# A change to a kernel

A Trainium2 kernel in raw Bass. Each change is traced through the code before it is run; then its result is given, and at the end why.

## The inputs

From the reference program:

~~~python
D_MODEL = 1024
BATCH = 1
SEQ = 256
DEPTH = 2
F32 = jnp.float32
PLE_DIM = 256
EPS = 1e-6
NEG = -1e30
TINY = 1e-30
SSD_W = D_MODEL
SSD_HEAD_DIM = 64
SSD_H = SSD_W // SSD_HEAD_DIM
SSD_G = 2
SSD_HG = SSD_H // SSD_G
SSD_N = 128
SSD_CONV = 5
SSD_XBC = SSD_W + 2 * SSD_G * SSD_N
SSD_CHUNK = 64
HG_W = D_MODEL
HG_HEAD_DIM = 128
HG_H = HG_W // HG_HEAD_DIM
HG_CHUNK = 16
ML_W = D_MODEL
ML_HEAD_DIM = 128
ML_H = ML_W // ML_HEAD_DIM
ML_CHUNK = 64
N_BRANCH = 3
D_FF = 2816
FFN_CONV = 3
IN_SIZES = (SSD_W, SSD_XBC, 2 * SSD_H,
            HG_W, 2 * HG_W, HG_W, HG_W,
            ML_W, ML_W, ML_W, 2 * ML_H, 2 * ML_H, ML_W,
            N_BRANCH * D_MODEL)
N_IN = sum(IN_SIZES)
DEPTH_2 = 1
MIX_WIDTH = D_MODEL
ATTN_WIDTH = MIX_WIDTH // 2
POOL_WIDTH = MIX_WIDTH - ATTN_WIDTH
N_DIFF_HEADS = 4
DIFF_HEAD_DIM = ATTN_WIDTH // (2 * N_DIFF_HEADS)
DIFF_VALUE_DIM = 2 * DIFF_HEAD_DIM
ROT_DIM = DIFF_HEAD_DIM // 4
ROPE_THETA = 500000.0
Q_BLOCK = 128
TOP_K_IN_GROUP = 2
def setup_inputs(seed=0):
    out = dict(first_inputs(seed))
    for name, value in second_inputs(seed + 1).items():
        if name != "x":
            out[name + "_2"] = value
    return out
def setup_inputs(seed=0):
    import zlib
    import numpy as np
    out = dict(_drawn_inputs(seed))
    spreads = {}
    factors = {'ssd_d': 6.849,
     'ssd_norm_g': 3.826,
     'hg_lb_raw': 5.278,
     'hg_norm_g': 6.539,
     'ml_i_bias': 8.0,
     'ml_norm_g': 7.413,
     'norm_ffn_g': 2.998,
     'ffn_conv_b': 3.005,
     'norm1_g_2': 8.0,
     'lambda_q1_2': 8.0,
     'lambda_k1_2': 8.0,
     'lambda_q2_2': 3.501,
     'lambda_k2_2': 8.0,
     'subln_g_2': 8.0,
     'pool_scale_2': 4.29,
     'norm2_g_2': 6.824,
     'b_router_group_2': 8.0,
     'b_router_expert_2': 8.0,
     'final_g_2': 2.957}
    for name, (base, spread) in spreads.items():
        noise = np.random.default_rng([zlib.crc32(name.encode()), seed]).standard_normal(out[name].shape)
        drawn = base * np.exp(spread * noise) if base else spread * noise
        out[name] = jnp.asarray(drawn.astype(out[name].dtype))
    for name, factor in factors.items():
        out[name] = (out[name] * factor).astype(out[name].dtype)
    return out
~~~

## The kernel

This version passes the check below. Parts that the changes do not touch are left out, as marked.

~~~python
from contextlib import ExitStack
import numpy as np
import concourse.bass as bass
from concourse import mybir
F32 = mybir.dt.float32
U32 = mybir.dt.uint32
F32R = mybir.dt.float32r
I32 = mybir.dt.int32
ONE_BITS = 0x3F800000
ALU = mybir.AluOpType
ACT = mybir.ActivationFunctionType
AX_X = mybir.AxisListType.X
P = 128
D = 1024
S = 256
KC = D // P
T = S // P
DEPTH = 2
# ... lines 19 to 33 left out
GBANKS = 3
# ... lines 35 to 42 left out
UNITS = len(KINDS)
# ... lines 44 to 61 left out
    use, out = 0, {}
# ... lines 63 to 78 left out
USE, USES = bank_uses()
# ... lines 80 to 104 left out
GROUPS, PER_GROUP = 4, 8
EXPERTS = GROUPS * PER_GROUP
# ... lines 107 to 113 left out
ROUTER = WOUT2 + 4
MOE = ROUTER + 1
# ... lines 116 to 124 left out
SLOTS = 32
# ... lines 126 to 182 left out
    def __init__(self, sem, per_layer, credit=0):
        self.sem, self.per, self.credit = sem, per_layer, credit
    def at(self, lay, n):
        return lay * self.per + (self.credit + n)
class Steps:
    def __init__(self, eng, sem):
        self.eng, self.sem, self.n = eng, sem, 0
    def done(self, ins):
        ins.then_inc(self.sem, 1)
        self.n += 1
    def wait(self, back=0):
        self.eng.wait_ge(self.sem, self.n - back)
def program(nc, stream, par_d, con_d, x_d, par2_d, con2_d, out, upto=None):
    ctx = ExitStack()
    with ctx:
        def sb(name, shape, dt=F32):
            return ctx.enter_context(nc.sbuf_tensor(name, shape, dt))
        def sem(name):
            return ctx.enter_context(nc.semaphore(name))
        with nc.sbuf_tensor("ring", [P, RING, UNIT], F32) as ring, nc.sbuf_tensor("arena", [P, 130, S], F32) as arena:
            pass
        ring_r = sb("ring_r", [P, RING, UNIT], F32R)
        as_r, at = {}, 0
# ... lines 206 to 211 left out
        with nc.sbuf_tensor("u", [P, KC, S], F32) as u:
# ... lines 213 to 215 left out
        with nc.sbuf_tensor("place_of_parameters", [P, UNIT], F32) as par_place:
# ... lines 217 to 219 left out
        with nc.sbuf_tensor("place_of_rows", [P, UNIT], F32) as rows_place:
# ... lines 221 to 231 left out
        rstd = sb("rstd", [P, 2, 2, S])
        small = sb("small", [P, 256])
        rowt = sb("rowt", [EXPERTS, S])
        mod = sb("mod", [P, 80])
        eps = sb("eps", [P, 1])
        path = sb("path", [P, 1])
        def chunks(at, n):
            return arena[:, at:at + n, :]
# ... lines 240 to 244 left out
        def flat(at, n):
            return arena[:, at:at + n, :].rearrange("p c s -> p (c s)")
# ... lines 247 to 255 left out
        HID, FT, PLE, PLG = 8, (98, 100), 42, 50
# ... lines 257 to 263 left out
        PADA, PADB, EA, WA, WAT, RD = 28, 33, (38, 42), (46, 48), (50, 52), 54
        HIDE, UAGAIN, ROW = (0, 4), 8, 128
# ... lines 266 to 278 stand in the diff
        mtmp = arena[0:8, XTOK:XTOK + 6, :].rearrange("p (i d) s -> p i d s", d=2)
        rtmp = arena[0:96, XTOK + 6:XTOK + 8, :]
# ... lines 281 to 292 left out
        def high_at(n):
# ... lines 294 to 298 left out
                return WSCAN[i]
            i -= len(SCAN)
# ... lines 301 to 306 stand in the diff
            return chunks_r(at, 16).rearrange("p (d h) s -> p d (h s)", d=2)[:, :, 0:4 * S]
        def scan_u(k, n):
# ... lines 309 to 323 left out
        def p2(name, i=0, n=1):
            at = PAR2[name]
            return flat(PAR2_AT, 3)[:, at + i:at + i + n]
# ... lines 327 to 329 left out
        par_in, con_in, stored = sem("par_landed"), sem("ones_landed"), sem("stored")
# ... lines 331 to 334 left out
        unit_done = signal("unit_done", UNITS)
        freed = [signal(f"bank{i}_read", USES_PER_BANK) for i in range(GBANKS)]
        center = signal("center_taps_done", 6 + 22)
        sq_ready = signal("squares_ready", 8)
        ss_ready = signal("square_sums_ready", 2)
        rs_ready = signal("rstd_ready", 2)
        u_ready = signal("u_ready", 16)
        ur_ready = signal("u_scaled_by_rstd", 4)
# ... lines 343 to 420 left out
        h_new = signal("h_sums_ready", 4)
# ... lines 422 to 425 left out
        rope_mm, rope_ok = sem("rope_turned"), sem("rope_done")
        v2T, v2T_cp = sem("v2_transposed"), sem("v2_copied")
        sc_ok, sc_max, sc_exp, w2_ok = sem("scores_ready"), sem("score_maxima"), sem("score_exps"), sem("diff_weights_ready")
        w2T, w2T_cp, o2_ok = sem("diff_weights_transposed"), sem("diff_weights_copied"), sem("diff_sums")
        o2_sq, o2_ss, o2_rs, o2_fin = sem("diff_squares"), sem("diff_square_sums"), sem("diff_rstd"), sem("diff_out")
        pool_d, pool_mm, pool_fin = sem("pool_means"), sem("pool_products"), sem("pool_out")
        r_sh, r_exp, r_w, r_T, r_wT = (sem(f"route_{n}") for n in
                                             ("shifted", "exps", "weights", "transposed", "rows"))
        wb_mm, wb_free = sem("expert_row_spread"), sem("expert_up_read")
        e4_freed = sem("expert_bank3_read")
        gate_ok, hide_ok, y2_fin = sem("expert_gate"), sem("expert_hidden"), sem("x_final")
        utT, utT_cp = sem("u_transposed"), sem("u_by_token_copied")
# ... lines 438 to 442 left out
        ye_cp, wn_cp, s_sum = sem("slot_outputs_copied"), sem("slot_weights_copied"), sem("slots_summed")
        B2 = DEPTH * UNITS
        def done2(m):
            return unit_done.sem, B2 + m + 1
# ... lines 447 to 611 left out
        for at, n in enumerate(tail):
# ... lines 613 to 626 left out
        n_layers = DEPTH if second else 1
# ... lines 628 to 630 left out
        in_order = [m for k, n in sched for m in
                    ([n] if k in ("unit", "products") else [ADA1 + 2 * n, ADA1 + 2 * n + 1] if k == "ada" else [])]
# ... lines 633 to 643 stand in the diff
        @block.sync
        def _(sp):
            total = n_units if upto and not second else B2 + MOE
            sp.dma_start(con[:, 0:2 * P], con_d[:, 0:2 * P]).then_inc(con_in, 16)
            for n in range(RING):
                if n == 0:
                    sp.wait_ge(x_in[1], 16)
                part = KC * 96 if n == 0 else UNIT
                sp.dma_start(ring[:, n, 0:part], stream[n][:, 0:part]).then_inc(landed[n], 16)
            sp.dma_start(con[:, 2 * P:NKEPT], con_d[:, 2 * P:NKEPT]).then_inc(con_rest, 16)
            sp.dma_start(con_layers[:], con_d[:, NKEPT:NCON]).then_inc(con_rest, 16)
            looped = min(total, B2) // RING
            with sp.Fori(1, looped) as i:
                for r in range(RING):
                    sp.wait_ge(unit_done.sem, i * RING + (r - RING + 1))
                    sp.dma_start(ring[:, r, :], stream[i * RING + r]).then_inc(landed[r], 16)
            def expert_unit(n):
                sp.dma_start(e_slot(n), stream[B2 + MOE + n]).then_inc(e_sem(n), 16)
# ... lines 662 to 678 left out
            if second:
# ... lines 680 to 688 left out
                sp.wait_ge(*done2(ROUTER))
                expert_unit(18)
                sp.wait_ge(utT, 4)
                expert_unit(19)
                for n in range(PLACES, 2 * PLACES):
                    sp.wait_ge(*done2(MOE + n - PLACES))
                    sp.dma_start(e_slot(n), stream[B2 + MOE + n]).then_inc(e_sem(n), 16)
                again = PLACES + E_ONCE
                rounds, rest = divmod(EXPERTS * 6 - 2 * PLACES, ERING)
                with sp.Fori(1, rounds + 1) as i:
                    for r in range(ERING):
                        sp.wait_ge(unit_done.sem, i * ERING + (B2 + MOE + again + r - ERING + 1))
                        sp.dma_start(e_slot(again + r), stream[i * ERING + (B2 + MOE + again + r)]).then_inc(e_landed[r], 16)
                for r in range(rest):
                    n = again + (rounds + 1) * ERING + r
# ... lines 704 to 712 stand in the diff
            pool.dma_start(mod[:, 64:72], par2_d[:, PAR2["c"]:PAR2["c"] + 8]).then_inc(par2_in, 16)
            for lay in range(n_layers):
# ... lines 715 to 724 left out
                for k in range(SSD_H):
                    if k >= 4:
                        pool.wait_ge(arg_ok.sem, arg_ok.at(lay, k - 3))
                    pool.dma_start(flat(SPREAD[k % 4], 2), rows_d[k:k + 1].broadcast_to([P, 2 * S])).then_inc(bc_in[k % 4], 16)
# ... lines 729 to 740 left out
        def _(pe):
# ... lines 742 to 747 left out
            def unit(lay, n):
# ... lines 749 to 771 left out
                bank = G[use % GBANKS]
# ... lines 773 to 1076 left out
            def norm2(n, pieces=range(4)):
                for j in pieces:
                    norm_sum(DEPTH, 4 * (n - 1), j)
# ... lines 1080 to 1244 left out
            for i in range(T):
                o = A[0][:, i * 64:i * 64 + 36]
                for k in range(KC):
                    if i == 0:
                        pe.wait_ge(u_ready.sem, u_ready.at(DEPTH, 2 * KC + k + 1))
                    for g in QUARTERS:
                        pe.matmul(o[g:g + 32], u[:, k, i * P + g:i * P + g + 32], w[:, k, 0:36], start=(k == 0), stop=False,
                                  skip_group_check=True)
                mm = pe.matmul(o, con[0:1, CON["ones"]:CON["ones"] + P], p2("b_route", 0, 36)[0:1], start=False, stop=True,
                               skip_group_check=True)
            mm.then_inc(unit_done.sem, 1)
            for q in range(4):
# ... lines 1257 to 1262 stand in the diff
                for j in range(T):
                    for g in QUARTERS:
                        pe.matmul(A[0][g:g + 32, 256 + 32 * i:288 + 32 * i], cn("fw", j * S + i * P + g, j * S + i * P + g + 32),
                                  member[:, j], start=(j == 0), stop=(j == T - 1), skip_group_check=True)
            for j in range(T):
                for g in QUARTERS:
# ... lines 1269 to 1287 stand in the diff
                    mm = pe.transpose(A[1][0:32, i * P:(i + 1) * P], small[:, 128 + 32 * i:160 + 32 * i], ident)
                mm.then_inc(r_T, 1)
# ... lines 1290 to 1295 left out
                with pe.Fori(0, (EXPERTS - 6) // 2) as i:
                    for a in range(2):
# ... lines 1298 to 1303 stand in the diff
                    pe.wait_ge(x_cp, q)
                for c in range(KC):
                    for i in range(T):
                        for g in QUARTERS:
                            mm = pe.matmul(G[1][g:g + 32, c * 2 * SLOTS:(c + 1) * 2 * SLOTS],
                                           utok[:, i, c * P + g:c * P + g + 32], pick2[:, i, :],
                                           start=(i == 0), stop=(i == T - 1), skip_group_check=True)
                mm.then_inc(x_mm, 1)
            def slot_gate_up(i, c):
# ... lines 1313 to 1318 left out
                for j in range(4):
# ... lines 1320 to 1322 left out
                    for k in range(2):
                        for g in QUARTERS:
                            mm = pe.matmul(G[0][g:g + 32, 0:S], xe[:, 2 * j + k, a * SLOTS:(a + 1) * SLOTS],
                                           w[:, k, g * 8:g * 8 + S], start=(j == k == 0), stop=(j == 3 and k == 1),
                                           skip_group_check=True)
# ... lines 1328 to 1343 left out
            def slot_down(i, c):
                r = i * 2
                pe.wait_ge(ht_cp, r + (c + 1))
                if c or not isinstance(r, int):
                    pe.wait_ge(ye_cp, r + c)
                for j in range(2):
# ... lines 1350 to 1352 left out
                    for k in range(2):
                        for g in QUARTERS:
                            mm = pe.matmul(G[2][g:g + 32, 0:S], hte[:, k, j, :],
                                           w[:, k, g * 8:g * 8 + S], start=(j == k == 0), stop=(j == 1 and k == 1),
                                           skip_group_check=True)
                    mm.then_inc(unit_done.sem, 1)
            def slot_sum(i, c):
# ... lines 1360 to 1371 stand in the diff
                pick_tokens(picks)
                slot_turn(i, c)
                slot_sum(i, c - 1)
                slot_down(i, c)
                slot_gate_up(i, c + 2)
                slot_turn(i, c + 1)
# ... lines 1378 to 1384 stand in the diff
                slot_turn(0, 0)
                pick_tokens(1)
# ... lines 1387 to 1392 stand in the diff
                with pe.Fori(0, PAIRS - 3) as i:
                    slot_pair(i, 4, i + 3)
                slot_gate_up(0, EXPERTS - 1)
                slot_turn(0, EXPERTS - 2)
                slot_sum(0, EXPERTS - 3)
                slot_down(0, EXPERTS - 2)
                slot_turn(0, EXPERTS - 1)
                slot_sum(0, EXPERTS - 2)
                slot_down(0, EXPERTS - 1)
                slot_sum(0, EXPERTS - 1)
            def moe_units(first, e_gate, e_down, start):
# ... lines 1404 to 1410 left out
                for j in range(4) if e_gate is not None else ():
# ... lines 1412 to 1414 left out
                    for b in range(4):
                        for c in range(2):
                            for k in range(2):
                                mm = pe.matmul(E4[b][:, c * S:(c + 1) * S], w[:, k, c * 512 + b * P:c * 512 + (b + 1) * P],
                                               arena[:, UAGAIN + 2 * j + k, :], start=(j == c == k == 0), stop=(j == 3 and k == 1),
                                               skip_group_check=True)
# ... lines 1421 to 1426 left out
                for j in range(2):
# ... lines 1428 to 1430 left out
                    for ch in range(KC):
                        for k in range(2):
                            mm = pe.matmul(A[ch // 2][:, ch % 2 * S:ch % 2 * S + S], w[:, k, ch * P:(ch + 1) * P],
                                           arena[:, HIDE[par_e] + 2 * j + k, :],
                                           start=(start and ch % 2 == 0 and j == k == 0),
                                           stop=False, skip_group_check=True)
                    mm.then_inc(unit_done.sem, 1)
                    n += 1
            pe.wait_ge(path_ok, 1)
            some_over = pe.value_load(path[0:1, 0:1].bitcast(I32), min_val=0, max_val=ONE_BITS)
            with pe.If(some_over == 0):
# ... lines 1442 to 1448 stand in the diff
            def unit(lay, n):
# ... lines 1450 to 1453 left out
                act.wait_ge(unit_done.sem, unit_done.at(lay, POS[n] + 1))
                if kind == "hi":
                    for i in range(T):
                        use = USE[n - 1 + i]
                        act.activation(hvtok[:, i, j // 2 * 512:j // 2 * 512 + 512], G[use % GBANKS][:, :], ACT.Copy)\
                            .then_inc(freed[use % GBANKS].sem, 1)
# ... lines 1460 to 1472 left out
                bank, f = G[USE[n] % GBANKS], freed[USE[n] % GBANKS]
                if kind == "rows":
                    act.activation(rows[:, :], bank[0:96, 0:S], ACT.Identity, bias=pc("row_b")[0:96]).then_inc(f.sem, 1)
                elif kind in ("xbc", "up"):
# ... lines 1477 to 1479 left out
                    for c in range(2):
# ... lines 1481 to 1484 left out
                        a = act.activation(arena[:, dst, :], bank[:, c * S:(c + 1) * S], ACT.Identity,
                                           scale=pc(wn, ch * width + width // 2), bias=pc(bn, ch))
# ... lines 1487 to 1498 left out
            def prime():
                act.preload_act_table_set("natural_log_exp_and_others")
# ... lines 1501 to 1512 left out
            def item(kind, k, lay):
# ... lines 1514 to 1600 left out
                elif kind == "ssd_log":
                    act.wait_ge(yss.sem, yss.at(lay, 1))
                    act.activation(rstd[:, 0].rearrange("p a s -> p (a s)"), A[0][:, :], ACT.Ln, scale=2.0 / D,
                                   bias=eps[:, 0:1]).then_inc(yln.sem, 1)
                elif kind == "ssd_root":
                    act.wait_ge(yln.sem, yln.at(lay, 1))
                    act.activation(rstd[:, 1].rearrange("p a s -> p (a s)"), rstd[:, 0].rearrange("p a s -> p (a s)"), ACT.Exp,
                                   scale=-0.5).then_inc(yrs.sem, 1)
# ... lines 1609 to 1656 left out
                elif kind in ("split", "hi"):
# ... lines 1658 to 1663 left out
                    elif k == OF["gh"] + 1:
                        act.wait_ge(unit_done.sem, unit_done.at(lay, POS[OF["bs"] + 6] + 1))
                    elif k == OF["gh"] + 3:
                        act.wait_ge(yh_fin.sem, yh_fin.at(lay, 1))
                    elif k == OF["up"]:
                        act.wait_ge(unit_done.sem, unit_done.at(lay, POS[last("bh")] + 1))
                    act.activation(high(k), scan_high_or_low(k, ring[:, POS[k] % RING, :]), ACT.Copy).then_inc(whi_ok.sem, 1)
                elif kind == "u_high":
                    act.wait_ge(hqk.sem, hqk.at(lay, 9))
                    for j in range(4):
                        act.activation(scan_u(2 * j, 2).rearrange("p c s -> p (c s)"), u[:, 2 * j:2 * j + 2, :].rearrange("p c s -> p (c s)"),
                                       ACT.Copy).then_inc(uhi_ok.sem, 1)
                elif kind == "hsplit":
                    act.wait_ge(hid_ok.sem, hid_ok.at(lay, k + 1))
                    act.activation(flat_r(HIDHI + k, 1), arena[:, HID + k, :], ACT.Copy)\
                        .then_inc(hhi_ok.sem, 1)
                elif kind == "hid":
                    act.wait_ge(*evac(lay, OF["up"] + k))
# ... lines 1682 to 1696 stand in the diff
                act.wait_ge(ss_ready.sem, ss_ready.at(DEPTH, n))
                rstd_of(A[4][:, 0:S], rstd[:, 0, 0, :], rstd[:, 1, 0, :], D, rs_ready)
            def modulate2(n):
                for c in range(KC if n == 2 else 6):
                    act.wait_ge(ur_ready.sem, ur_ready.at(n - 2, c // 2 + 1))
                    scale, shift = ((48, 0), (56, 24))[n - 2]
                    act.activation(u[:, c, :], u[:, c, :], ACT.Identity, scale=mod[:, scale + c:scale + c + 1],
                                   bias=mod[:, shift + c:shift + c + 1]).then_inc(u_ready.sem, 1)
# ... lines 1705 to 1721 left out
            def exps(hd):
# ... lines 1723 to 1725 left out
                for i in range(T):
                    for c in range(2):
                        n = 4 * (hd % 2) + 2 * c + i
                        act.activation(arena[:, EA[hd % 2] + 2 * c + i, :], A[hd % 2 * 2 + c][:, i * S:(i + 1) * S], ACT.Exp,
                                       scale=HD2 ** -0.5, bias=small[:, 8 + n:9 + n],
                                       accum_out=small[:, 16 + n:17 + n]).then_inc(sc_exp, 1)
# ... lines 1732 to 1762 left out
            act.activation(flat(SQ, 4), flat(O2, 4), ACT.Square).then_inc(o2_sq, 1)
            prime()
            act.wait_ge(o2_ss, 1)
            for n in range(2):
                a = act.activation(flat(RD + 2 * n, 2), A[2 + n][:, :], ACT.Ln, scale=1.0 / P, bias=eps[:, 0:1])
            st.done(a)
            st.wait()
            for n in range(2):
                act.activation(flat(RD + 2 * n, 2), flat(RD + 2 * n, 2), ACT.Exp, scale=-0.5).then_inc(o2_rs, 1)
            norm2(3)
            modulate2(3)
            if upto == "attn":
                return
            act.wait_ge(r_sh, 1)
            act.activation(small[:, 8:16], small[:, 0:8], ACT.Exp).then_inc(r_exp, 1)
            act.wait_ge(r_sh, 2)
            act.activation(small[:, 18:20], small[:, 16:18], ACT.Exp).then_inc(r_exp, 1)
            for q in range(4):
# ... lines 1781 to 1789 stand in the diff
                    act.activation(arena[:, HIDE[0] + j, :], E4[j][:, 0:S], ACT.Silu).then_inc(gate_ok, 1)
                gate_again(0, 1)
# ... lines 1792 to 1797 stand in the diff
                    act.wait_ge(hide_ok, e * 4 + (j + 1))
                    act.activation(arena[:, HIDE[parity] + j, :], E4[j][:, 0:S], ACT.Silu).then_inc(gate_ok, 1)
            def slots_in(q):
                act.wait_ge(x_mm, q + 1)
                act.activation(flat(XE, 2), G[1][:, :], ACT.Copy).then_inc(x_cp, 1)
            def gate(r, c):
                act.wait_ge(unit_done.sem, r * 6 + (B2 + MOE + (6 * c + 2 if c or not isinstance(r, int) else 4)))
# ... lines 1805 to 1839 stand in the diff
            V = nc.vector
            stt, tt, ts = V.scalar_tensor_tensor, V.tensor_tensor, V.tensor_scalar
            def taps(lay, n, width, wn, chans, dsts):
                bank, f = G[USE[n] % GBANKS], freed[USE[n] % GBANKS]
# ... lines 1844 to 1858 left out
            def unit(lay, n):
# ... lines 1860 to 1874 left out
                bank, f = G[USE[n] % GBANKS], freed[USE[n] % GBANKS]
# ... lines 1876 to 1894 left out
            def decay_args(k, lay, e, spread, col, ready):
                w, row = flat(e, 3), flat(spread, 2)
# ... lines 1897 to 1912 left out
            def item(kind, k, lay):
# ... lines 1914 to 2249 left out
                elif kind == "ple_add":
                    dve.wait_ge(*evac(lay, OF["pleg"] + k))
                    dve.wait_ge(ple_cp.sem, ple_cp.at(lay, 1))
                    g = flat(PLG + 2 * k, 2)
                    st.done(tt(g, g, flat(PLE + 2 * k, 2), ALU.mult))
                    st.wait()
                    tt(g, g, h[:, 2 * k:2 * k + 2, :].rearrange("p c s -> p (c s)"), ALU.add).then_inc(h_new.sem, 1)
            def norm2(n, scale, shift):
# ... lines 2258 to 2269 stand in the diff
                        .then_inc(ur_ready.sem, 1)
            V.memset(eps[:], EPS).then_inc(eps_set, 1)
# ... lines 2272 to 2277 left out
            for k in range(PAIRS1):
                dve.wait_ge(*evac(DEPTH - 1, ADA1 + 2 * k))
# ... lines 2280 to 2404 left out
            turned(3)
            for n in (3, 4, 5):
                dve.wait_ge(freed[PAIR_BANK[n][0]].sem, PAIR_BANK[n][1] + 1)
            st.done(stt(mod[:, 56:64], mod[:, 32:40], 1.0, p2("n2_g", 0, 8), ALU.add, ALU.mult))
            for hd in range(HEADS2):
                dve.wait_ge(o2_rs, hd // 2 + 1)
                ins = stt(arena[:, O2 + hd, :], arena[:, O2 + hd, :], mod[:, 73:74], arena[:, RD + hd, :], ALU.mult, ALU.mult)
            ins.then_inc(o2_fin, 1)
            for m in range(WOUT2, ROUTER):
                dve.wait_ge(*done2(m))
                for c in range(2):
                    n = 2 * (m - WOUT2) + c
                    ins = stt(h[:, n, :], OUT_BANK[m - WOUT2][:, c * S:(c + 1) * S], mod[:, 16 + n:17 + n], h[:, n, :], ALU.mult, ALU.add)
                ins.then_inc(h_new.sem, 1)
            norm2(3, 56, 24)
            dve.wait_ge(ur_ready.sem, ur_ready.at(1, 4))
            dve.wait_ge(u_ready.sem, u_ready.at(DEPTH, 2 * KC + 6))
            for c in (6, 7):
                ts(u[:, c, :], u[:, c, :], mod[:, 56 + c:57 + c], mod[:, 24 + c:25 + c], ALU.mult, ALU.add).then_inc(u_ready.sem, 1)
# ... lines 2424 to 2497 left out
            ts(path[:, 0:1], small[:, 36:37], SLOTS + 0.5 if upto != "dense" else 0.5, None, ALU.is_gt).then_inc(path_ok, 1)
            members = flat(MEMBER, 1)[:, 0:64].rearrange("p (i n) -> p i n", i=T)
            op(tt(slot, A[0][:, 256:320].rearrange("p (i n) -> p i n", i=T), members, ALU.mult))
            op(ts(slot, slot, -1.0, None, ALU.add))
            def dense():
# ... lines 2503 to 2506 left out
                with dve.Fori(0, (EXPERTS - 2) // 2) as i:
                    for a in range(2):
# ... lines 2509 to 2514 stand in the diff
                tt(arena[0:32, ROW, :], rowt[:, :], one[:, e, :].broadcast_to([32, S]), ALU.mult).then_inc(r_wT, 1)
# ... lines 2516 to 2528 left out
            def slot_hidden(r, c):
                dve.wait_ge(sg_ok, r + (c + 1))
                if c or not isinstance(r, int):
                    dve.wait_ge(ht_mm, r + c)
                tt(arena[0:64, HSE, :], arena[0:64, SGE, :], G[0][64:128, 0:S], ALU.mult).then_inc(hs_ok, 1)
            def slot_turned(r, c):
                dve.wait_ge(ht_mm, r + (c + 1))
                V.tensor_copy(flat(HTE, 1)[:, 0:4 * SLOTS], A[4][:, 0:4 * SLOTS]).then_inc(ht_cp, 1)
# ... lines 2537 to 2542 stand in the diff
            def pair_picks(q):
                iota = c2("iota", 0, SLOTS).rearrange("p (i e s) -> p i e s", i=1, e=1).broadcast_to(ITEMS)
                at = slots2[:, :, q, :].rearrange("p i (e s) -> p i e s", s=1).broadcast_to(ITEMS)
                if not isinstance(q, int) or q:
                    dve.wait_ge(x_mm, q)
                    dve.wait_ge(pkw_ok, q)
                tt(pick, at, iota, ALU.is_equal).then_inc(pick_ok, 1)
            def pair_weights(q):
# ... lines 2551 to 2554 left out
                tt(pickw, pick, w, ALU.mult).then_inc(pkw_ok, 1)
            def compact():
                pair_picks(0)
                pair_weights(0)
                pair_picks(1)
                slot_hidden(0, 0)
# ... lines 2561 to 2576 stand in the diff
            with dve.If(some_over == 0):
# ... lines 2578 to 2588 stand in the diff
def units_by_token(w):
    return w.reshape(2, 4, P, 2, 512).transpose(3, 0, 2, 1, 4).reshape(4, P, UNIT)
def by_channel(v):
    return v.reshape(-1, P).T
def layer_units(i, lay, ada):
    sizes = (("z", D), ("xbc", 1536), ("dt", 32), ("hq", D), ("hf", 2 * D), ("hi", D), ("hg", D), ("mq", D), ("mk", D),
             ("mv", D), ("mi", 16), ("mf", 16), ("mo", D), ("gates", 3 * D))
    seg, at = {}, 0
# ... lines 2597 to 2668 left out
def kernel(**inputs):
# ... lines 2670 to 2681 left out
    nc = _bacc.Bacc("TRN2", target_bir_lowering=False, num_devices=1)
    args = [nc.dram_tensor(name, a.shape, F32, kind="ExternalInput").ap() for name, a in arrays.items()]
# ... lines 2684 to 2687 stand in the diff
~~~

## The check

Each version is built for the chip and then run in the instruction-level simulator with its race detector on. The run must end, and the outputs must be finite and agree with the reference within bounds. A version can fail by a data race, a semaphore race, a deadlock, NaN or inf, wrong values, a read of memory that it has not written, or a refusal by the build. The simulator fills memory that was never written with NaN and refuses most reads of bytes that still belong to an earlier tile. The race detector takes semaphore waits and drains, with what follows from them, as order. Queue order serves between TensorE's matmuls and transposes, except in the row-tile case below; on another engine it does not order a compute instruction's write after an earlier compute instruction's read, whatever the distance. It also counts as data races, when nothing orders them, two engines on one PSUM bank and 32-partition quadrant, reads included; two matmuls from different row tiles of one tiling mode into one bank and quadrant; and two Pool instructions in which different Q7 cores both read or both write the same 16 partitions, the cores being counted from each operand's start partition. A wait on an engine's compute instruction covers its earlier compute instructions. Most reads of SBUF or PSUM bytes last written under another tensor's name are refused, padding included.

## Change 1, to the kernel above

~~~diff
--- before.py
+++ after.py
@@ -266,13 +266,16 @@
         ADA, ROPE = (60, 62), 104
         LOGITS, ROUTE, MEMBER = 124, 125, 127
         ADA_L = (66, 96, 16)
-        UTOK, XE, SGE, HSE, HTE, YE, PK, PKW, WNOW = 0, 8, 10, 11, 12, 13, 129, 128, (14, 15)
+        UTOK, XE, SGE, HSE, HTE, YE, PICKS, GAIN, WNOW = 0, 8, 10, 11, 12, 13, 129, 128, (14, 15)
         ONCE_AT = {2: 64, 3: 72, 4: 80, 5: 88, 6: 96, 7: 32}
         E_AT = {0: 40, 1: 48, 2: 56, 3: 24, 7: 16, 8: 104, 9: 112}
         E_RING = {4: WOUT2 + 1, 5: WOUT2 + 2, 6: WOUT2 + 3, 10: ROUTER}
         CON2_AT, PAR2_AT = 114, 121
-        banks = [ctx.enter_context(nc.psum_tensor(f"bank{i}", [P, 512], F32)) for i in range(8)]
-        G, A = banks[:GBANKS], banks[GBANKS:]
+        def bank(i):
+            return ctx.enter_context(nc.psum_tensor(f"bank{i}", [P, 512], F32))
+        G = [bank(i) for i in range(GBANKS)]
+        four = ctx.enter_context(nc.psum_tensor("banks_by_token", [P, 4, 512], F32))
+        A = [four[:, q, :] for q in range(4)] + [bank(GBANKS + 4)]
         E4 = G + [A[4]]
         ident = con[:, CON["ident"]:CON["ident"] + P]
         ones = con[:, CON["ones"]:CON["ones"] + P]
@@ -301,6 +304,8 @@
             return WHI2[i % 3] if i < len(MID) else WHI[(i - len(MID)) % 3]
         def high_before(n):
             return [m for m in SPLIT if m < n and high_at(m) == high_at(n)][-1:]
+        def by_token(t):
+            return four[:, :, t * S:(t + 1) * S]
         def halves(at, b):
             return chunks(at, 16).rearrange("p (d h) s -> p d (h s)", d=2)[:, :, 4 * b * S:4 * (b + 1) * S]
         def halves_r(at):
@@ -633,11 +638,12 @@
         n_units = len(in_order)
         assert in_order == ORDER[:n_units] and (upto and not second or n_units == UNITS)
         utok = flat(UTOK, 8).rearrange("p (i n) -> p i n", i=T)
-        pick, pickw = (flat(at, 1)[:, 0:4 * SLOTS].rearrange("p (i e s) -> p i e s", i=T, e=2) for at in (PK, PKW))
-        pick2 = flat(PK, 1)[:, 0:4 * SLOTS].rearrange("p (i n) -> p i n", i=T)
+        pick, pickw = (flat(PICKS, 1)[:, at:at + 4 * SLOTS].rearrange("p (i e s) -> p i e s", i=T, e=2) for at in (0, 4 * SLOTS))
+        pick2 = flat(PICKS, 1)[:, 0:4 * SLOTS].rearrange("p (i n) -> p i n", i=T)
         xe = flat(XE, 2).rearrange("p (c n) -> p c n", c=KC)
         hte = flat(HTE, 1)[:, 0:4 * SLOTS].rearrange("p (b h s) -> p b h s", b=2, h=2)
         PAIRS = EXPERTS // 2
+        final_gain = rstd[:].rearrange("p a b s -> p (a b s)")
         rows_d = nc.dram_tensor("rows_scratch", (SSD_H + ML_H, 2 * S), F32, kind="Internal").ap()
         block = ctx.enter_context(nc.Block())
         assert 12 == ERING and B2 % RING == 0
@@ -704,9 +710,10 @@
                     sp.wait_ge(*done2(MOE + n - ERING))
                     sp.dma_start(e_slot(n), stream[B2 + MOE + n]).then_inc(e_landed[r], 16)
             if not upto or upto == "dense":
-                for n in range(2):
-                    sp.wait_ge(y2_fin, 5 + n)
-                    sp.dma_start(out[:, n * 4 * S:(n + 1) * 4 * S], flat(4 * n, 4)).then_inc(stored, 16)
+                for n in range(T):
+                    sp.wait_ge(rs_ready.sem, rs_ready.at(DEPTH, 5 + n))
+                    sp.wait_ge(y2_fin, 1 + n)
+                    sp.dma_start(out[:, n * D:(n + 1) * D], flat(UTOK + 4 * n, 4)).then_inc(stored, 16)
                 sp.wait_ge(stored, 32)
         @block.gpsimd
         def _(pool):
@@ -1257,6 +1264,10 @@
                 for c in range(4):
                     mm = pe.transpose(A[1 + q][:, c * P:(c + 1) * P], u[:, q % 2 * 4 + c, q // 2 * P:(q // 2 + 1) * P], ident)
                 mm.then_inc(utT, 1)
+            for c in range(KC):
+                mm = pe.matmul(G[c // 4][:, c % 4 * P:(c % 4 + 1) * P], p2("fin2_g", c).broadcast_to([P, P]), ident,
+                               start=True, stop=True)
+            mm.then_inc(utT, 1)
             pe.wait_ge(r_mem, 1)
             member = flat(MEMBER, 1)[:, 0:64].rearrange("p (i n) -> p i n", i=T)
             for i in range(T):
@@ -1269,19 +1280,30 @@
                     mm = pe.matmul(A[0][g:g + 32, 320:352], ones[:, g:g + 32], member[:, j], start=(j == 0), stop=(j == T - 1),
                                    skip_group_check=True)
             mm.then_inc(r_cum, 1)
+            for c in range(KC):
+                g = c // 2 * 32
+                mm = pe.matmul(G[2][g:g + 32, c % 2 * P:(c % 2 + 1) * P], mod[:, 40 + c:41 + c].broadcast_to([P, 32]), ident,
+                               start=True, stop=True)
+            mm.then_inc(utT, 1)
+            def h_by_token():
+                for t in range(T):
+                    for c in range(KC):
+                        mm = pe.matmul(A[c // 2][:, t * S + c % 2 * P:t * S + (c % 2 + 1) * P], h[:, c, t * P:(t + 1) * P], ident,
+                                       start=(t == 0 and c % 2 == 0), stop=False, skip_group_check=True)
+                return mm
             def spread_row(e):
                 pe.wait_ge(wb_free, e + 1)
                 pe.wait_ge(r_wT, e + 2)
                 pe.matmul(A[4][:, 0:S], ones[0:32, :], arena[0:32, ROW, :], start=True, stop=True).then_inc(wb_mm, 1)
             def dense():
-                pe.wait_ge(utT_cp, 4)
+                pe.wait_ge(utT_cp, 7)
                 for q in range(4):
                     for c in range(2):
                         for i in range(T):
                             mm = pe.transpose(A[1 + q][:, c * S + i * P:c * S + (i + 1) * P],
                                               utok[:, i, (2 * q + c) * P:(2 * q + c + 1) * P], ident)
                     mm.then_inc(utT, 1)
-                pe.wait_ge(utT_cp, 8)
+                pe.wait_ge(utT_cp, 11)
                 moe_units((0, 0), 0, None, False)
                 pe.wait_ge(r_w, 1)
                 for i in range(T):
@@ -1298,6 +1320,8 @@
                         moe_units((i, 34 + 6 * a), i * 2 + (a + 6), (i * 2 + (a + 5), (a + 1) % 2), False)
                         spread_row(i * 2 + (a + 6))
                 moe_units((0, UNITS2 - MOE - 2), None, (EXPERTS - 1, 1), False)
+                pe.wait_ge(h_new.sem, h_new.at(DEPTH, 8))
+                h_by_token().then_inc(ss_ready.sem, 1)
             def pick_tokens(q):
                 pe.wait_ge(pick_ok, q + 1)
                 if not isinstance(q, int) or q:
@@ -1360,12 +1384,11 @@
                 r = i * 2
                 pe.wait_ge(ye_cp, r + (c + 1))
                 pe.wait_ge(wn_cp, r + (c + 1))
-                start = isinstance(r, int) and c == 0
-                for n in range(2):
+                for t in range(T):
                     for g in QUARTERS:
                         row = slice(g, g + 32)
-                        mm = pe.matmul(A[g // 32][:, n * S:n * S + S], flat(YE, 1)[row, n * P:(n + 1) * P],
-                                       arena[row, WNOW[c % 2], :], start=(start and n == 0), stop=False, skip_group_check=True)
+                        mm = pe.matmul(A[g // 32][:, t * S:(t + 1) * S], arena[row, WNOW[c % 2], t * P:(t + 1) * P],
+                                       flat(YE, 1)[row, :], start=False, stop=False, skip_group_check=True)
                 mm.then_inc(s_sum, 1)
             def slot_pair(i, c, picks):
                 slot_gate_up(i, c + 1)
@@ -1378,7 +1401,7 @@
                 slot_sum(i, c)
                 slot_down(i, c + 1)
             def compact():
-                pe.wait_ge(utT_cp, 4)
+                pe.wait_ge(utT_cp, 7)
                 pick_tokens(0)
                 slot_gate_up(0, 0)
                 slot_gate_up(0, 1)
@@ -1387,6 +1410,7 @@
                 slot_down(0, 0)
                 slot_gate_up(0, 2)
                 slot_turn(0, 1)
+                h_by_token()
                 slot_sum(0, 0)
                 slot_down(0, 1)
                 slot_pair(0, 2, 2)
@@ -1442,7 +1466,6 @@
                 compact()
             with pe.Else():
                 dense()
-            norm2(4)
         @block.scalar
         def _(act):
             st = Steps(act, act_step)
@@ -1682,15 +1705,11 @@
                     act.activation(arena[:, FT[k % 2], :], arena[:, FT[k % 2], :], ACT.Silu).then_inc(silu_ok.sem, 1)
             def norm2(n):
                 x = h[:].rearrange("p c s -> p (c s)")
-                if n == 4:
-                    prime()
                 for j in range(4 if n > 1 else 0):
                     if n == 2:
                         act.wait_ge(u_ready.sem, u_ready.at(DEPTH, 2 * j + 2))
                     elif n == 3:
                         act.wait_ge(h_new.sem, h_new.at(DEPTH, j + 1))
-                    elif n == 4:
-                        act.wait_ge(y2_fin, j + 1)
                     if n == 3 and j == 2:
                         prime()
                     act.activation(flat(SQ + 2 * j, 2), x[:, j * 512:(j + 1) * 512], ACT.Square).then_inc(sq_ready.sem, 1)
@@ -1781,9 +1800,15 @@
                 act.wait_ge(utT, q + 1)
                 act.activation(utok[:, q // 2, q % 2 * 512:q % 2 * 512 + 512], A[1 + q][:, :], ACT.Copy)\
                     .then_inc(utT_cp, 1)
+            act.wait_ge(utT, 5)
+            act.wait_ge(ur_ready.sem, ur_ready.at(1, 4))
+            for n in range(2):
+                act.activation(final_gain[:, n * 512:(n + 1) * 512], G[n][:, :], ACT.Copy).then_inc(utT_cp, 1)
+            act.wait_ge(utT, 6)
+            act.activation(flat(GAIN, 1), G[2][:, 0:S], ACT.Copy).then_inc(utT_cp, 1)
             def dense():
                 for q in range(4):
-                    act.wait_ge(utT, 5 + q)
+                    act.wait_ge(utT, 7 + q)
                     act.activation(flat(UAGAIN + 2 * q, 2), A[1 + q][:, :], ACT.Copy).then_inc(utT_cp, 1)
                 act.wait_ge(*done2(MOE + 3))
                 for j in range(4):
@@ -1792,6 +1817,8 @@
                 with act.Fori(0, EXPERTS // 2 - 1) as i:
                     gate_again(i * 2 + 1, 0)
                     gate_again(i * 2 + 2, 1)
+                prime()
+                act.wait_ge(ss_ready.sem, ss_ready.at(DEPTH, 4))
             def gate_again(e, parity):
                 act.wait_ge(unit_done.sem, e * 6 + (B2 + MOE + 8))
                 for j in range(4):
@@ -1805,35 +1832,38 @@
                 if c or not isinstance(r, int):
                     act.wait_ge(hs_ok, r + c)
                 act.activation(arena[0:64, SGE, :], G[0][0:64, 0:S], ACT.Silu).then_inc(sg_ok, 1)
-            def outputs(r, c):
-                act.wait_ge(unit_done.sem, r * 6 + (B2 + MOE + (6 * c + 10 if c < EXPERTS - 1 else 6 * EXPERTS)))
-                if c or not isinstance(r, int):
-                    act.wait_ge(ye_cp, r + c)
-                act.activation(arena[:, YE, :], G[2][:, 0:S], ACT.Copy).then_inc(ye_cp, 1)
             def compact():
                 slots_in(0)
                 gate(0, 0)
                 gate(0, 1)
                 slots_in(1)
-                outputs(0, 0)
                 gate(0, 2)
-                outputs(0, 1)
                 with act.Fori(0, PAIRS - 2) as i:
                     gate(i * 2, 3)
                     slots_in(i + 2)
-                    outputs(i * 2, 2)
                     gate(i * 2, 4)
-                    outputs(i * 2, 3)
                 gate(0, EXPERTS - 1)
-                outputs(0, EXPERTS - 2)
-                outputs(0, EXPERTS - 1)
+                prime()
+                act.wait_ge(s_sum, EXPERTS)
             act.wait_ge(path_ok, 1)
             some_over = act.value_load(path[0:1, 0:1].bitcast(I32), min_val=0, max_val=ONE_BITS)
             with act.If(some_over == 0):
                 compact()
             with act.Else():
                 dense()
-            norm2(4)
+            for t in range(T):
+                ins = act.activation(flat(XE + 4 * t, 4).rearrange("p (q n) -> p q n", q=4), by_token(t), ACT.Square,
+                                     accum_out=small[:, 40 + t:41 + t])
+            st.done(ins)
+            st.wait()
+            st.done(act.activation(small[:, 46:48], small[:, 40:42], ACT.Ln, scale=1.0 / D, bias=eps[:, 0:1]))
+            st.wait()
+            act.activation(small[:, 48:50], small[:, 46:48], ACT.Exp, scale=-0.5).then_inc(rs_ready.sem, 1)
+            act.wait_ge(rs_ready.sem, rs_ready.at(DEPTH, 4))
+            act.wait_ge(sq_ready.sem, sq_ready.at(DEPTH, 8 + 1))
+            for t in range(T):
+                o = flat(UTOK + 4 * t + 2, 2)
+                act.activation(o, o, ACT.Identity, scale=small[:, 48 + t:49 + t]).then_inc(y2_fin, 1)
         @block.vector
         def _(dve):
             st = Steps(dve, dve_step)
@@ -2258,12 +2288,8 @@
                 dve.wait_ge(rs_ready.sem, rs_ready.at(DEPTH, n))
                 if shift is None:
                     for c in range(KC):
-                        ins = stt(h[:, c, :] if n == 1 else arena[:, c, :], (chunks(PLG, KC) if n == 1 else h)[:, c, :], p2(scale, c),
-                                  rstd[:, 1, 0, :], ALU.mult, ALU.mult)
-                        if n == 1:
-                            ins.then_inc(u_ready.sem, 1)
-                        if n != 1 and c in (3, KC - 1):
-                            ins.then_inc(y2_fin, 1)
+                        stt(h[:, c, :], chunks(PLG, KC)[:, c, :], p2(scale, c), rstd[:, 1, 0, :], ALU.mult, ALU.mult)\
+                            .then_inc(u_ready.sem, 1)
                     return
                 for j in range(4):
                     tt(u[:, 2 * j:2 * j + 2, :], h[:, 2 * j:2 * j + 2, :], rstd[:, 1, 0:1, :].broadcast_to([P, 2, S]), ALU.mult)\
@@ -2509,6 +2535,11 @@
                         dve.wait_ge(unit_done.sem, (i * 2 + a) * 6 + (B2 + MOE + 10))
                         hidden(i * 2 + (a + 2), a)
                 dve.wait_ge(*done2(UNITS2 - 1))
+                for c in range(KC):
+                    ins = stt(h[:, c, :], A[c // 2][:, c % 2 * S:c % 2 * S + S], mod[:, 40 + c:41 + c], h[:, c, :], ALU.mult, ALU.add)
+                    if c % 2:
+                        ins.then_inc(h_new.sem, 1)
+                dve.wait_ge(ss_ready.sem, ss_ready.at(DEPTH, 4))
             def hidden(e, parity):
                 one = ident[0:32, 0:32].rearrange("p (e o) -> p e o", o=1)
                 dve.wait_ge(r_wT, e + 1)
@@ -2537,6 +2568,11 @@
                 if c >= 2 or not isinstance(r, int):
                     dve.wait_ge(s_sum, r + (c - 1))
                 V.tensor_copy(arena[:, WNOW[c % 2], :], A[4][:, S:2 * S]).then_inc(wn_cp, 1)
+            def outputs(r, c):
+                dve.wait_ge(unit_done.sem, r * 6 + (B2 + MOE + (6 * c + 10 if c < EXPERTS - 1 else 6 * EXPERTS)))
+                if not c and isinstance(r, int):
+                    dve.wait_ge(utT_cp, 7)
+                tt(arena[:, YE, :], G[2][:, 0:S], arena[:, GAIN, :], ALU.mult).then_inc(ye_cp, 1)
             slots2 = slot.rearrange("p i (q e) -> p i q e", e=2)
             w2 = small[:, 128:192].rearrange("p (i q e) -> p i q e", i=T, e=2)
             ITEMS = [P, T, 2, SLOTS]
@@ -2561,16 +2597,20 @@
                 for e in range(2):
                     slot_turned(0, e)
                     slot_hidden(0, e + 1)
+                    outputs(0, e)
                 with dve.Fori(0, PAIRS - 2) as i:
                     pair_weights(i + 1)
                     pair_picks(i + 2)
                     for a in range(2):
                         slot_turned(i * 2, 2 + a)
                         slot_hidden(i * 2, 3 + a)
+                        outputs(i * 2, 2 + a)
                 pair_weights(PAIRS - 1)
                 slot_turned(0, EXPERTS - 2)
                 slot_hidden(0, EXPERTS - 1)
+                outputs(0, EXPERTS - 2)
                 slot_turned(0, EXPERTS - 1)
+                outputs(0, EXPERTS - 1)
                 dve.wait_ge(s_sum, EXPERTS)
             dve.wait_ge(path_ok, 1)
             some_over = dve.value_load(path[0:1, 0:1].bitcast(I32), min_val=0, max_val=ONE_BITS)
@@ -2578,11 +2618,15 @@
                 compact()
             with dve.Else():
                 dense()
-            for c in range(KC):
-                ins = stt(h[:, c, :], A[c // 2][:, c % 2 * S:c % 2 * S + S], mod[:, 40 + c:41 + c], h[:, c, :], ALU.mult, ALU.add)
-                if c % 2:
-                    ins.then_inc(y2_fin, 1)
-            norm2(4, "fin2_g", None)
+            for t in range(T):
+                ins = tt(flat(UTOK + 4 * t, 4).rearrange("p (q n) -> p q n", q=4), by_token(t),
+                         final_gain.rearrange("p (q n) -> p q n", q=4), ALU.mult)
+            ins.then_inc(sq_ready.sem, 1)
+            dve.wait_ge(sq_ready.sem, sq_ready.at(DEPTH, 8 + 1))
+            dve.wait_ge(rs_ready.sem, rs_ready.at(DEPTH, 4))
+            for t in range(T):
+                o = flat(UTOK + 4 * t, 2)
+                ts(o, o, small[:, 48 + t:49 + t], None, ALU.mult).then_inc(rs_ready.sem, 1)
 def units(w):
     n = w.shape[1]
     return w.reshape(KC, P, n // UC, UC).transpose(2, 1, 0, 3).reshape(n // UC, P, UNIT)
@@ -2684,4 +2728,4 @@
     out = nc.dram_tensor("out", (P, KC * S), F32, kind="ExternalOutput").ap()
     program(nc, *args, out)
     r = _run(nc, [arrays], core_ids=[0])
-    return r.results[0]["out"].reshape(P, KC, S).transpose(2, 1, 0).reshape(1, S, D)
+    return r.results[0]["out"].reshape(P, T, D).transpose(1, 0, 2).reshape(1, S, D)
~~~

### Trace

1. The diff, in order.
- Constants: PK/PKW become PICKS=129, and GAIN=128 is new.
- PSUM: banks 3 to 6 become one tensor `four`, A[0..3] are its rows, and A[4] is bank 7.
- `by_token(t)` is `four[:, :, t*S:(t+1)*S]`.
- `pick` and `pickw` share chunk 129. `final_gain` is all of `rstd`.
- SP stores from UTOK after `rs_ready` 5+n and `y2_fin` 1+n.
- PE puts the final gain in G[0], G[1] and the mod gate in G[2], adding two `utT` increments. `h_by_token` is new. The dense `utT_cp` counts shift, `slot_sum` is turned, and norm2(4) goes.
- ACT copies the gains out, loses `outputs`, and squares `by_token`.
- DVE gains `outputs`, the dense h update and the final multiply by `final_gain`.
- The host reshape changes.

2. Bank allocation. G takes banks 0-2, `four` is [P,4,512] fp32, so 8 KiB or banks 3-6, and A[4] is the eighth. Total 16 KiB per partition, exactly PSUM. Each A[q] is one whole bank. This fits.

3. Counts of `utT` and `utT_cp`. PE increments four times for q, then 5 (G[0], G[1]) and 6 (G[2]). ACT waits 5, then 6, and raises `utT_cp` to 4+2+1 = 7. Dense waits 7, PE raises `utT` to 7..10, ACT waits `7 + q`, giving `utT_cp` 8..11, and PE waits 11. SP's `utT` 4 still stands. All agree.

4. Is the gate gain in the layout of YE? For c=5, g=64, columns 128:256; the output row m, column n is mod[n,45], by the identity. YE quarter 64 holds channels 512..767, and its columns 128.. are chunk 5. The layout matches. G[0], G[1] hold fin2_g for channels 0..1023 on all partitions, also right.

5. Does overwriting `rstd` race with norm2(3)? ACT first does `act.wait_ge(ur_ready.sem, ur_ready.at(1, 4))`, which DVE raises after its last read of `rstd[:, 1, 0:1]`. That DVE read itself follows ACT's Exp through `rs_ready`. Closed by that wait. GAIN at chunk 128 no longer overlaps the picks: offsets 0 and 128 of chunk 129 end at 256.

6. `h_by_token` and `slot_sum`. The first start is t=0 with c even: it clears the bank's bits, and c odd and t=1 overwrite clear columns, as the Trainium skill's PSUM page states for matmuls without `first_mm`. Afterwards `slot_sum` with start=False adds. For g=96, t=1, A[3] columns 256:512 take tokens 128..255 times channels 768..1023, which is where h chunks 6 and 7 went. The row tiles g use separate banks. A K=128 write followed by a K=32 write in one bank is not two row tiles of one tiling mode. A[0] is free: DVE read its counts before `pick_ok`; A[1..3] were read before `utT_cp` 4.

7. Does moving `outputs` to DVE lock the loop? First trip: DVE does turned(0), hidden(1), outputs(0), needing unit_done base+10. PE has issued gate_up 0 and 1 (8 units), turn 0, and down 0 (10), and down 0 needs `ht_cp` 1. PE turn 1 needs hidden(1), which DVE issues before outputs(0). Middle, c=2: PE does gate_up 3, pick 2, turn 2, sum 1, down 2. DVE, after outputs(1), does pair_weights(1), pair_picks(2), turned(2) (s_sum 1), hidden(3), outputs(2) at 22 units: gates 0..3 give 16, downs 0..2 give 6. gate_up 4 comes after down 2 and needs hidden(3), issued earlier. Last: outputs(30) waits 190 = 128 + 62 and outputs(31) waits 192. No cycle appears; the waits inside pair_weights are left out.

8. The removed `ye_cp` self-wait. Write c of YE must follow slot_sum(c-1). PE issues sum(c-1) before down(c), and `unit_done` for down(c) comes from a matmul that completes after it. sum(c-1) also waited for `ye_cp` c, so the previous DVE write is covered. DVE waits `utT_cp` 7 before it first reads GAIN. `slot_down` waits `ye_cp` r+c before rewriting G[2]. Closed.

9. The ending counters. sq_ready: norms 2 and 3 gave 8, and DVE's final multiply gives 9, the value ACT awaits. rs_ready: 3 norms, ACT's Exp gives 4, DVE's two scalings give 5 and 6, matching SP. The two engines increment it in an order fixed by DVE's wait on 4. ss_ready 4 exists in dense only and is awaited there only. The stored token layout agrees with `reshape(P, T, D).transpose(1, 0, 2)`.

10. Scratch of the ending. ACT's squares write chunks 8..15, over XE, YE and WNOW, after `act.wait_ge(s_sum, EXPERTS)`, which covers PE's reads. DVE writes chunks 0..7, utok, also after s_sum 32. Each instruction has one PSUM tensor input, legal for both engines.

11. Who reads banks 3-6 at the end, and when? ACT, after s_sum 32, issues `act.activation(flat(XE + 4 * t, 4)..., by_token(t), ACT.Square, ...)` for t=0 and 1. Each covers [128, 4, 256], so all four banks in all four quadrants. DVE, after its own `dve.wait_ge(s_sum, EXPERTS)`, issues `tt(..., by_token(t), final_gain..., ALU.mult)` for t=0 and 1 over the same banks and quadrants. Could a semaphore place one engine's reads before the other's? DVE's waits on `sq_ready` 9 and `rs_ready` 4 come after both tt reads. ACT's wait on `sq_ready` 9 comes after its squares, Ln and Exp. The handshake protects the later SBUF scaling, not the PSUM reads.

12. Might the dense branch differ, or the differing t help? Dense ends with both engines waiting `ss_ready` 4, the same release for both. Different t only changes columns, while the bank and quadrant stay the same. The Trainium skill's PSUM page says ScalarE-read with VectorE-read on one bank and quadrant raises `PSUM_COLLISION`, even at disjoint columns. The removed code had DVE read the A banks into h first, with ACT then squaring h in SBUF behind `y2_fin`; that separation went with it.

13. Weighing. Steps 2-10 leave no earlier fault in the printed lines. Step 11 is unordered on every schedule and on both branches: ACT and DVE are released together onto banks 3-6. The values would otherwise come out right. The forecast is a data race reported as a PSUM bank conflict between the final Square reads and the final gain multiply.

Verdict before the run: it fails with a data race (chance of passing: 4 in 100).

### Result

The version failed with a data race.

~~~text
PsumBankConflict: PSUM bank conflict (core 0): DVE READ(banks_by_token) and the earlier Activation READ(banks_by_token) both use PSUM bank 3, partitions 0-31, and nothing orders them: the earlier instruction is Activation instruction #964 and engine DVE is only synchronized with Activation instructions through #963.
Prior Instruction I-17245 : ACT Activation out=[dt.float32@arena_set+2048:[[33280, 128], [1, 1024]], dt.float32@small_set+40:[[256, 128], [1, 1]]] in=[dt.float32@banks_by_token_set:[[2048, 128], [512, 4], [1, 256]], 0, 1, 0] func=ActivationFunctionType.Square 
Current Instruction I-21065 : DVE TensorTensor out=[dt.float32@arena_set:[[33280, 128], [1, 1024]]] in=[dt.float32@banks_by_token_set:[[2048, 128], [512, 4], [1, 256]], dt.float32@rstd_set:[[1024, 128], [1, 1024]]] op=AluOpType.mult 
~~~

## Trying a fix

Step 11 found it. Activation #964 is the last `Square` over `by_token(t)`, and DVE, synchronized only through #963, runs the `final_gain` product on the same bank 3, partitions 0-31. DVE must wait for `rs_ready` 4, raised after both squares, before its products.

~~~diff
--- before.py
+++ after.py
@@ -2619,4 +2619,5 @@
             with dve.Else():
                 dense()
+            dve.wait_ge(rs_ready.sem, rs_ready.at(DEPTH, 4))
             for t in range(T):
                 ins = tt(flat(UTOK + 4 * t, 4).rearrange("p (q n) -> p q n", q=4), by_token(t),
@@ -2624,5 +2625,4 @@
             ins.then_inc(sq_ready.sem, 1)
             dve.wait_ge(sq_ready.sem, sq_ready.at(DEPTH, 8 + 1))
-            dve.wait_ge(rs_ready.sem, rs_ready.at(DEPTH, 4))
             for t in range(T):
                 o = flat(UTOK + 4 * t, 2)
~~~

ACT's `Exp` follows both squares, so `rs_ready` 4 orders their bank reads before DVE's products on either branch. ACT waits for `sq_ready` 9 only after raising that count, so no cycle forms. No increment changes, and the wait still guards `small[:, 48:50]`. The remaining risk is a fault hidden in the final scaling, the stores or the values, which the stopped run never reached; the printed counts and layouts agree. Chance of passing: 88 in 100.

The patched version failed with a data race.

~~~text
RaceCondition: Single-core race (core 0)
READ(arena) without proper synchronization with prior op WRITE(arena) which is DVE instruction #2150, but this READ is only synchronized with DVE instructions through #2149.
Prior Instruction I-21066 : DVE TensorTensor wait:S[rstd_ready]>=8 out=[dt.float32@arena_set:[[33280, 128], [1, 1024]]] in=[dt.float32@banks_by_token_set:[[2048, 128], [512, 4], [1, 256]], dt.float32@rstd_set:[[1024, 128], [1, 1024]]] op=AluOpType.mult 
[cut]
~~~

### A second try, on top of the first

The bank conflict is gone; a fault that it hid now shows. A READ of arena is ordered only through DVE #2149, while #2150, I-21066, writes chunks 0 to 3 as the product for t=0. The reader is cut off; likely it is a final scaling, which trusts `sq_ready.at(DEPTH, 8 + 1)`. PE's `norm_sum(DEPTH, 4 * (n - 1), j)` sets four counts apart for each of norms 1, 2 and 3, so norm 3 likely ends at 12. Step 9 counted only norms 2 and 3, since norm 1's squares are not in the printed ACT loop. A wait for 9 is then met during norm 3 and guards nothing. The change set that number in both engines. The product's increment is the thirteenth, so both waits need `12 + 1`.

~~~diff
--- before.py
+++ after.py
@@ -1861,5 +1861,5 @@
             act.activation(small[:, 48:50], small[:, 46:48], ACT.Exp, scale=-0.5).then_inc(rs_ready.sem, 1)
             act.wait_ge(rs_ready.sem, rs_ready.at(DEPTH, 4))
-            act.wait_ge(sq_ready.sem, sq_ready.at(DEPTH, 8 + 1))
+            act.wait_ge(sq_ready.sem, sq_ready.at(DEPTH, 12 + 1))
             for t in range(T):
                 o = flat(UTOK + 4 * t + 2, 2)
@@ -2624,5 +2624,5 @@
                          final_gain.rearrange("p (q n) -> p q n", q=4), ALU.mult)
             ins.then_inc(sq_ready.sem, 1)
-            dve.wait_ge(sq_ready.sem, sq_ready.at(DEPTH, 8 + 1))
+            dve.wait_ge(sq_ready.sem, sq_ready.at(DEPTH, 12 + 1))
             for t in range(T):
                 o = flat(UTOK + 4 * t, 2)
~~~

With twelve squares counted, 13 is reached only when DVE's second product completes, which covers the first. Both engines then scale finished data, and SP stores after `rs_ready` 5 and 6 and `y2_fin` 1 and 2. If norm 1 added no counts, 13 would never come and the run would deadlock, but the race and the index `4 * (n - 1)` speak against that. Wrong values remain a small risk. Chance of passing: 90 in 100.

The patched version passed the check.

The pass confirms both mends in the simulator; the patched version was not run on a chip. It cures both faults. The base of 12, inferred past `norm_sum`'s left-out body, is borne out: a count never reached would deadlock, one met early would race. The first try's "the printed counts and layouts agree" is false, since `8 + 1` was four too low. Its "Activation #964 is the last `Square`" is false too: the message's output at `small_set+40` and `arena_set+2048` marks #964 as the square for t=0, the first of the two. The mend stands, since `rs_ready` 4 comes after both. DVE's products give up overlap with ACT's squares, which must go while each instruction covers all four banks, and with `Ln` and `Exp`, which need not. Waiting in ACT for DVE's products before its squares would also serve.

## Why change 1 failed

The deciding rule is in the first message and on the Trainium skill's PSUM page: two engines in one bank and quadrant conflict when nothing orders them, reads included. At its end the base kernel read these banks on DVE alone, and ACT squared `h` behind `y2_fin`.

The second fault has its own rule: once earlier increments have met a wait for at least a count, it orders no later increment before what follows it.

On a chip the result would be at risk too wherever the reads overlap in time: the page measured ScalarE-read with VectorE-read raising `PSUM_COLLISION`, with mostly wrong data for colliding readers.

The trace in hindsight. The forecast of the trace was right; step 11 decided it, and step 12 extends it to both branches.

Step 9's `sq_ready` count is false: "norms 2 and 3 gave 8" leaves out the four of norm 1; its `rs_ready` and `ss_ready` counts stand. Step 11's "The handshake protects the later SBUF scaling" is therefore false, and the second run showed a read of the product's output left unordered. Step 13's "The values would otherwise come out right" rested on it. Its "Steps 2-10 leave no earlier fault in the printed lines" holds only for what runs before the bank reads; the miscounted wait comes after them. The patched version lacks this second fault through `12 + 1` in both engines. Step 7 left the `pair_weights` waits open; the pass settles them for the simulator, on the branch that the check's inputs take.

To carry over. When a change lets ScalarE and VectorE both read matmul results straight from PSUM, look for a wait between their reads per bank and quadrant. When a shared counter is reused, derive its base from its waits in the removed or neighbouring code, since a threshold already passed does not order the increment that comes later.
